# A change to a kernel

A Trainium2 kernel in Tile. Each change is traced through the code before it is run; then its result is given, and at the end why.

## The inputs

From the reference program:

~~~python
D_MODEL = 1024
BATCH = 1
SEQ = 256
DEPTH = 2
N_MIXERS = 4
HEAD_DIM = 64
N_HEADS = D_MODEL // HEAD_DIM
ROT_DIM = HEAD_DIM // 4
ROPE_THETA = 500000.0
Q_BLOCK = 128
DIL_CONFIGS = ((128, 1), (512, 4), (2048, 16))
N_HEADS_DIL = 8
DIL_GROUP_WIDTH = N_HEADS_DIL * HEAD_DIM
DIL_IN_WIDTH = len(DIL_CONFIGS) * 3 * DIL_GROUP_WIDTH
IDX_HEADS = 8
IDX_DIM = 64
TOPK_TOKENS = 256
DSA_IN_WIDTH = 3 * D_MODEL + IDX_HEADS * IDX_DIM + IDX_DIM + IDX_HEADS
MOBA_BLOCK = 256
MOBA_TOPK = 3
MOBA_Q_CHUNK = 32
D_FF = 4 * D_MODEL
PLE_DIM = 256
EPS = 1e-6
GRID_W = 64
CTX_LEN = 256
ROPE_THETA_2 = 10000.0
N_MOD = 6
MLA_HEADS = 8
MLA_NOPE = 64
MLA_ROPE = 32
MLA_V = 64
MLA_Q_RANK = 384
MLA_KV_RANK = 256
POOL_WINDOWS = (2, 4, 8, 16)
POOL_WIDTH = 512
POOL_GROUP = POOL_WIDTH // len(POOL_WINDOWS)
MIX0_IN = MLA_Q_RANK + MLA_KV_RANK + MLA_ROPE + POOL_WIDTH
MIX0_OUT = MLA_HEADS * MLA_V + POOL_WIDTH
GQA_HEADS = 8
GQA_KV_HEADS = 2
GQA_HEAD_DIM = 128
D_FF_2 = 2816
CONV_W = 3
def setup_inputs(seed=0):
    out = dict(first_inputs(seed))
    for name, value in second_inputs(seed + 1).items():
        if name != "x":
            out[name + "_2"] = value
    return out
def setup_inputs(seed=0):
    import zlib
    import numpy as np
    out = dict(_drawn_inputs(seed))
    spreads = {}
    factors = {'g_ple': 7.303,
     'ctx_2': 2.94,
     'b_mod_2': 2.848,
     'mla_g_q_2': 8.0,
     'mla_g_kv_2': 8.0,
     'pool_scale_2': 6.97,
     'gqa_g_q_2': 8.0,
     'gqa_g_k_2': 8.0,
     'ffn_conv_b_2': 8.0}
    for name, (base, spread) in spreads.items():
        noise = np.random.default_rng([zlib.crc32(name.encode()), seed]).standard_normal(out[name].shape)
        drawn = base * np.exp(spread * noise) if base else spread * noise
        out[name] = __import__('jax').numpy.asarray(drawn.astype(out[name].dtype))
    for name, factor in factors.items():
        out[name] = (out[name] * factor).astype(out[name].dtype)
    return out
~~~

## The kernel

This version passes the check below. Parts that the changes do not touch are left out, as marked.

~~~python
# ... lines 1 to 4 stand in the diff
from concourse import mybir
from concourse._compat import with_exitstack
F32 = mybir.dt.float32
F32R = mybir.dt.float32r
BF16 = mybir.dt.bfloat16
I32 = mybir.dt.int32
AF = mybir.ActivationFunctionType
ALU = mybir.AluOpType
AX = mybir.AxisListType
PSUM = bass.MemoryType.PSUM
DRAM = bass.MemoryType.DRAM
D = 1024
T = 256
KC = D // 128
FF1 = 4096
# ... lines 20 to 25 left out
FILL = dict(sb1=5.0, sb2=1.25, sb3=0.5, sb_end=6.0, sbd=6.0, sbm=0.8, m0=1.0, mix0=8.5, mix1=8.5, f1c=1.6,
            f1d=8.0, post0=9.6, post1=12.0, dp0=5.6, dp1=8.0, ple0=10.0, ple1=10.0, dl0=3.38, dl1=7.65, dl2=2.4,
            dl3=3.0, dl4=3.82, dl_end=4.0, dlm=1.0, dd=0.0, mp=1.05, ma=1.5, dm=10.2, f2=15.0, f2m=1.5, f2c=1.68,
            pre2=8.5, gq0=0.24, gq1=1.75)
DIL = ((128, 1), (512, 4), (2048, 16))
C_ID, C_NU, C_NO, C_SB, C_D0, C_D1 = 0, 128, 256, 384, 768, 1152
C_IF, C_A, C_C1, C_S1, C_ONE, C_END = 1920, 1928, 1992, 2248, 2376, 2380
def shape_constants():
    p = np.arange(128)
    c = np.zeros((128, C_END), np.float32)
    c[:, C_ID:C_ID + 128] = np.eye(128)
# ... lines 37 to 41 left out
    for g, (window, dil) in enumerate(DIL):
# ... lines 43 to 54 left out
    ca, sa = axial(32)
# ... lines 56 to 58 left out
    c[:, C_A:C_A + 32] = pack(ca)
# ... lines 60 to 66 left out
    for g, w in enumerate(POOL_WINDOWS):
# ... lines 68 to 73 left out
def pi_parts(m):
# ... lines 75 to 77 left out
    for _ in range(2):
# ... lines 79 to 81 left out
        parts.append(float(v))
        rest -= v
    parts.append(float(np.float32(rest)))
    return float(np.float32(1.0 / two_pi)), parts
@with_exitstack
def two_block_kernel(ctx: ExitStack, tc: tile.TileContext, a: dict, out: bass.AP, dbg=None):
    nc = tc.nc
    dbg = dbg or {}
    act, vec, gp, pe = nc.scalar, nc.vector, nc.gpsimd, nc.tensor
    const = ctx.enter_context(tc.tile_pool(name="const", bufs=1))
    wsp = ctx.enter_context(tc.tile_pool(name="wsp", bufs=4))
    whp = ctx.enter_context(tc.tile_pool(name="whp", bufs=4))
    mainp = ctx.enter_context(tc.tile_pool(name="mainp", bufs=8))
    tmpp = ctx.enter_context(tc.tile_pool(name="tmpp", bufs=2))
    rowp = ctx.enter_context(tc.tile_pool(name="rowp", bufs=2))
    smallp = ctx.enter_context(tc.tile_pool(name="smallp", bufs=8))
    fillp = ctx.enter_context(tc.tile_pool(name="fillp", bufs=1))
    dramp = ctx.enter_context(tc.tile_pool(name="dramp", bufs=1, space=DRAM))
    accp = ctx.enter_context(tc.tile_pool(name="accp", bufs=2, space=PSUM))
    mmp = ctx.enter_context(tc.tile_pool(name="mmp", bufs=2, space=PSUM))
    fxp = ctx.enter_context(tc.tile_pool(name="fxp", bufs=2, space=PSUM))
    def acc2():
        return accp.tile([128, 1024], F32, tag="acc", name="acc")
    def mm1():
        return mmp.tile([128, 512], F32, tag="mm", name="mm")
    def fx1():
        return fxp.tile([128, 512], F32, tag="fx", name="fx")
    def small(n=1):
        return smallp.tile([128, 16], F32, tag="s", name="s")[:, 0:n]
    def f32(x):
        return x.bitcast(F32)
    def save(name, t):
        if name in dbg:
            nc.sync.dma_start(out=dbg[name].rearrange("(t p) d -> p t d", p=128), in_=t)
    ident = const.tile([128, 128], F32, name="ident")
# ... lines 117 to 139 left out
        return wsp.tile([128, 1024], F32, tag="ws", name="ws")
    def wload(parts, n):
        st = stage()
        o = 0
        for src, shape in parts:
            w = int(np.prod(shape))
            dst = st[:, o:o + w]
            if len(shape) == 2:
                dst = dst.rearrange("p (x y) -> p x y", x=shape[0])
            nc.sync.dma_start(out=dst, in_=src)
            o += w
        h = whp.tile([128, 1024], F32R, tag="wh", name="wh")
        l = whp.tile([128, 1024], F32R, tag="wl", name="wl")
        for c in range(0, n, 512):
            s = slice(c, min(c + 512, n))
            act.copy(out=h[:, s], in_=st[:, s])
            vec.tensor_sub(out=l[:, s], in0=st[:, s], in1=f32(h[:, s]))
        return h[:, 0:n], l[:, 0:n]
    def rows_of(w, kc0, kn, c0, cn):
        return w[kc0 * 128:(kc0 + kn) * 128, c0:c0 + cn].rearrange("(k p) c -> p k c", p=128)
# ... lines 160 to 169 stand in the diff
    def row(src):
        t = rowp.tile([128, 1024], F32, tag="row", name="row")
        n = src.shape[-1]
        nc.sync.dma_start(out=t[:, 0:n], in_=src.partition_broadcast(128))
        return t[:, 0:n]
    def tmp(shape=(128, 1024)):
        n = int(np.prod(shape[1:]))
        return tmpp.tile([128, 1024], F32, tag="t4", name="t4")[:, 0:n]
    def rstd_of(ss, n, w):
        v = small(w)
        vec.tensor_scalar(out=v, in0=ss, scalar1=1.0 / n, scalar2=EPS, op0=ALU.mult, op1=ALU.add)
        r = small(w)
        gp.tensor_tensor(out=r, in0=v, in1=neghalf.to_broadcast([128, w]), op=ALU.pow)
        return r
    def rstd(src, n):
        j = tmpp.tile([128, 1024], BF16, tag="junk", name="junk", bufs=1)
        ss = small()
        act.activation(out=j[:, 0:n], in_=src, func=AF.Square, accum_out=ss)
        return rstd_of(ss, n, 1)
    def flip_group(src, grp, tt, bank):
        th, tl = grp
        cn = th.shape[1]
        ps = bank()
        for j in range(cn):
            pe.transpose(ps[:, j * 128:(j + 1) * 128], src[:, j * 128:(j + 1) * 128], ident)
        pv = ps[:, 0:cn * 128].rearrange("p (c t) -> p c t", c=cn)
        put_split(th[:, :, tt * 128:(tt + 1) * 128], tl[:, :, tt * 128:(tt + 1) * 128], pv)
    def to_T(src, f, tt, bank):
        c0 = 0
        for grp in f.groups:
# ... lines 200 to 221 stand in the diff
            per = 2 if paired else 4
            for c0 in range(0, n, per):
                cn = min(per, n - c0)
                if paired:
                    t = alloc([128, 2, cn, T], F32R, name)
                    th, tl = t[:, 0], t[:, 1]
                else:
                    th = alloc([128, cn, T], F32R, name + "h")
                    tl = alloc([128, cn, T], F32R, name + "l")
                self.groups.append((th, tl))
                for c in range(cn):
                    self.H.append(th[:, c, :])
                    self.L.append(tl[:, c, :])
        def put(self, c, src):
            put_split(self.H[c], self.L[c], src)
    def m4(shape, dt, name):
        return mainp.tile(shape, dt, tag="m4", name=name)
    def c4(shape, dt, name):
        return fillp.tile(shape, dt, tag="c4", name=name, bufs=11)
# ... lines 241 to 251 stand in the diff
        i = 0
        while i < n:
            m = 2 if i == n - 2 else 1
            kcs = order[i:i + m]
            tok_blocks(y, [(u.H[k], u.L[k]) for k in kcs], [wblock(w, k, 1, 0, 1024) for k in kcs],
                       i == 0, i + m == n)
            i += m
        return y
    queues = {"ctx": [], "mod": [], "main": []}
    credit = {"ctx": 0.0, "mod": 0.0, "main": 0.0}
    open_banks = {"ctx": False, "mod": False, "main": False}
    rival = {"ctx": "mod", "mod": "ctx"}
    ctx_ok = [True]
    dense = [0.0]
    def fill_step(q):
        try:
            w = next(queues[q][0])
            open_banks[q] = w < 0
            credit[q] -= abs(w)
        except StopIteration:
            open_banks[q] = False
            queues[q].pop(0)
            if q == "mod":
                credit[q] = 0.0
    def clean(q):
        while open_banks[q]:
            fill_step(q)
    def fill(n, q="ctx"):
        if q in rival:
            clean(rival[q])
        credit[q] += n
        while credit[q] > 0 and queues[q]:
            fill_step(q)
        if not queues[q]:
            credit[q] = 0.0
    def drain(g, q="ctx"):
        while g in queues[q]:
            fill(1 - credit[q], q)
    def drain_main():
        while queues["main"]:
            fill_step("main")
        credit["main"] = 0.0
    def until_dense(n):
        clean("mod")
# ... lines 296 to 301 stand in the diff
        elif ctx_ok[0]:
            fill(n)
# ... lines 304 to 312 stand in the diff
    gp.memset(sel[:, 0:1], 1.0)
    def setup_masks():
        st = stage()
        nc.sync.dma_start(out=st[:, 0:640], in_=ca[:, C_NU:C_NU + 640])
        vec.tensor_copy(out=ident_b, in_=ident)
        vec.tensor_copy(out=nu, in_=st[:, 0:128])
        vec.tensor_copy(out=no, in_=st[:, 128:256])
        vec.tensor_copy(out=sbm, in_=st[:, 256:640])
    def setup_cond():
        cr = tmp((128, 128))
        nc.sync.dma_start(out=cr[0:8, :], in_=a["c_2"].rearrange("b (k p) -> (b k) p", p=128))
        nc.sync.dma_start(out=cr[8:16, :], in_=a["c_ctx_2"].rearrange("(k p) -> k p", p=128))
        ps = fx1()
        pe.transpose(ps[:, 0:16], cr[0:16, :], ident[0:16, 0:16])
        gp.memset(cst, 0.0)
        act.activation(out=cst[:, :, 0:2], in_=ps[:, 0:16].rearrange("p (r k) -> p k r", r=2), func=AF.Silu)
    def setup_later():
        nc.sync.dma_start(out=misc, in_=ca[:, C_IF:C_END])
        pi = smallp.tile([128, 2], I32, name="posi")
        nc.sync.dma_start(out=pi, in_=a["positions"].rearrange("b (t p) -> p (b t)", p=128))
        pf = small(2)
        vec.tensor_copy(out=pf, in_=pi)
        ang = small(16)
        for tt in range(2):
            vec.tensor_scalar(out=ang[:, tt * 8:tt * 8 + 8], in0=misc_at(C_IF, 8), scalar1=pf[:, tt:tt + 1],
                              scalar2=None, op0=ALU.mult)
        magic = 12582912.0
        for m in (1024.0, 1.0):
            inv, parts = pi_parts(m)
            k = small(16)
            vec.tensor_scalar(out=k, in0=ang, scalar1=inv, scalar2=None, op0=ALU.mult)
            vec.tensor_scalar(out=k, in0=k, scalar1=magic, scalar2=None, op0=ALU.add)
            vec.tensor_scalar(out=k, in0=k, scalar1=-magic, scalar2=None, op0=ALU.add)
            for c in parts:
                nxt = small(16)
                vec.scalar_tensor_tensor(out=nxt, in0=k, scalar=-c, in1=ang, op0=ALU.mult, op1=ALU.add)
                ang = nxt
        lim = 3.1415925
        vec.tensor_scalar(out=ang, in0=ang, scalar1=lim, scalar2=-lim, op0=ALU.min, op1=ALU.max)
        ab = small(16)
# ... lines 353 to 355 left out
    def setup_last():
        st = stage()
        nc.sync.dma_start(out=st[:, 0:384], in_=ca[:, C_D0:C_D0 + 384])
        vec.tensor_copy(out=dm0, in_=st[:, 0:384])
        st = stage()
        nc.sync.dma_start(out=st[:, 0:768], in_=ca[:, C_D1:C_D1 + 768])
        vec.tensor_copy(out=dm1, in_=st[:, 0:768])
        for i in range(2):
# ... lines 364 to 366 left out
            ps = fx1()
            pe.transpose(ps[:, 0:88], cr[0:88, :], ident[0:88, 0:88])
# ... lines 369 to 371 left out
        ps = fx1()
        pe.transpose(ps[:, 0:4], cr[0:4, :], ident[0:4, 0:4])
        vec.tensor_copy(out=pscale, in_=ps[:, 0:4])
    mod = [dramp.tile([2, 6 * D], F32, name=f"mod{i}") for i in range(2)]
    mod_done = set()
    def mod_row(i, r, m):
        assert (i, m // 2) in mod_done
        return row(mod[i][r, m * D:(m + 1) * D])
    def gemv_gen(i, grps):
        w = a["w_mod_2"][i]
        for grp in grps:
            bt = fillp.tile([128, 512], F32, tag="xd", name="gvb", bufs=2)
            gp.memset(bt, 0.0)
            src = a["b_mod_2"][i, grp * 2048:(grp + 1) * 2048].rearrange("(q n) -> q n", q=4)
            for q in range(4):
                nc.sync.dma_start(out=bt[32 * q:32 * q + 2, :], in_=src[q, :].partition_broadcast(2))
            ps = fx1()
            for kc in range(8):
                for hf in range(2):
                    st = stage()
                    c0 = grp * 2048 + hf * 1024
                    nc.sync.dma_start(out=st, in_=w[kc * 128:(kc + 1) * 128, c0:c0 + 1024])
# ... lines 394 to 399 left out
            vec.scalar_tensor_tensor(out=mt, in0=ps, scalar=one_t[:, grp:grp + 1], in1=bt, op0=ALU.add, op1=ALU.add)
            for q in range(4):
                c0 = grp * 2048 + q * 512
                nc.sync.dma_start(out=mod[i][:, c0:c0 + 512], in_=mt[32 * q:32 * q + 2, :])
            mod_done.add((i, grp))
            yield 0.1
    def gemv_vec(p, tag, bufs, i, grp, nr):
        w = a["w_mod_2"][i]
        for half in range(nr):
            c0 = grp * 2048 + half * 1024
            accs = [p.tile([128, 2, 512], F32, tag=tag, name="ga", bufs=bufs) for _ in range(2)]
            for kc in range(8):
                for hf in range(3 - nr):
                    st = stage()
                    c1 = c0 + hf * 1024
                    nc.sync.dma_start(out=st, in_=w[kc * 128:(kc + 1) * 128, c1:c1 + 1024])
                    for r in range(nr):
                        o = accs[hf + r].rearrange("p q n -> p (q n)")
                        c = cst[:, kc, r:r + 1]
                        if kc == 0:
                            vec.tensor_scalar(out=o, in0=st, scalar1=c, scalar2=None, op0=ALU.mult)
                        else:
                            vec.scalar_tensor_tensor(out=o, in0=st, scalar=c, in1=o, op0=ALU.mult, op1=ALU.add)
                    yield
            clean("ctx")
            one = one_t[:, grp:grp + 1] if nr == 1 else float(2 * grp + half in (1, 4))
            bt = fillp.tile([128, 512], F32, tag="xd", name="gvb", bufs=2)
            gp.memset(bt, 0.0)
            ps = fx1()
            mt = tmp((128, 512))
            for q in range(4):
                c1 = c0 + (q if nr == 1 else q % 2) * 512
# ... lines 432 to 434 left out
            vec.scalar_tensor_tensor(out=mt, in0=ps, scalar=one, in1=bt, op0=ALU.add, op1=ALU.add)
            for q in range(4):
                c1 = c0 + (q if nr == 1 else q % 2) * 512
                r = 0 if nr == 1 else q // 2
                nc.sync.dma_start(out=mod[i][r:r + 1, c1:c1 + 512], in_=mt[32 * q:32 * q + 1, :])
            yield
        mod_done.add((i, grp))
    def post_norm(y, g, tt):
        r = rstd(y, D)
        t = tmp()
        vec.tensor_mul(out=t, in0=y, in1=g)
        vec.scalar_tensor_tensor(out=h[:, tt, :], in0=t, scalar=r, in1=h[:, tt, :], op0=ALU.mult, op1=ALU.add)
    def gated_add(y, g, tt):
        t = tmp()
        vec.tensor_mul(out=t, in0=y, in1=g)
        vec.tensor_add(out=h[:, tt, :], in0=h[:, tt, :], in1=t)
    def stick(u):
        w_in, w_out = a["w_in_sb"][0], a["w_out_sb"][0]
        with tc.tile_pool(name="sb", bufs=2) as p:
            o = Feat(m4, 8, "o", paired=True)
            qkv = {}
            def proj(g):
# ... lines 457 to 459 left out
                for part, dst in ((0, qT), (1, kT)):
                    blocks = [wblock(w_in, b * 4, 4, part * D + g * 256, 256) for b in range(2)]
                    ps = mm1()
                    for c in range(2):
                        for kc in range(8):
                            bh, bl = blocks[kc // 4]
                            s = slice(c * 128, (c + 1) * 128)
                            mm3(ps[:, c * 256:(c + 1) * 256], bh[:, kc % 4, s], bl[:, kc % 4, s],
# ... lines 468 to 476 left out
                blocks = [wblock(w_in, b * 4, 4, 2 * D + g * 256, 256) for b in range(2)]
                ps = mm1()
                for tt in range(2):
                    for kc in range(8):
                        bh, bl = blocks[kc // 4]
                        s = slice(tt * 128, (tt + 1) * 128)
                        mm3(ps[:, tt * 256:(tt + 1) * 256], u.H[kc][:, s], u.L[kc][:, s],
                            bh[:, kc % 4, :], bl[:, kc % 4, :], kc == 0, kc == 7)
# ... lines 485 to 489 left out
            def attend(g):
                qT, kT, v = qkv.pop(g)
                zs, parts = [], []
                for j in range(2):
                    z = acc2().rearrange("p (h n) -> p h n", h=2)
                    zs.append(z)
                    for hh in range(2):
                        pe.matmul(z[:, hh, 0:384], ident_b, sbm, start=True, stop=False)
                    for hh in range(2):
                        s = slice(64 * hh, 64 * hh + 64)
                        pe.matmul(z[:, hh, 0:256], kT[s, j, 0:128], qT[s, j, :], start=False, stop=False)
                    for hh in range(2):
                        s = slice(64 * hh, 64 * hh + 64)
# ... lines 503 to 505 left out
                    first = act.activation(out=e, in_=zv, func=AF.Abs)
                    if g == 0 and j == 0:
                        with tc.issue_after(first.ins if hasattr(first, "ins") else first):
# ... lines 509 to 511 left out
                    vec.scalar_tensor_tensor(out=e, in0=zv, scalar=0.0, in1=e, op0=ALU.max, op1=ALU.add)
# ... lines 513 to 515 left out
                    parts.append((sh, sl))
                    if j == 0:
                        yield FILL["sb3"]
                yield FILL["sb1"]
                for j in range(2):
                    z = zs[j]
                    sh, sl = parts[j]
                    for hh in range(2):
                        for x in (sh, sl):
                            pe.matmul(z[:, hh, 128:256], no, x[:, hh, 256:384], start=False, stop=False,
                                      skip_group_check=True)
                            pe.matmul(z[:, hh, 0:384], nu, x[:, hh, :], start=False, stop=x is sl,
# ... lines 528 to 530 left out
                    yield FILL["sb2"]
                    ps = mm1()
# ... lines 533 to 539 left out
                    yield FILL["sb3"]
# ... lines 541 to 545 left out
            fill(FILL["m0"], "mod")
            for g in range(4):
                if g < 3:
                    queues["main"].append(proj(g + 1))
                for t in attend(g):
                    work(t)
                    if g < 3:
                        fill(FILL["sbm"], "mod")
                drain_main()
                if g == 2:
                    drain(g_mod0a, "mod")
                    until_dense(FILL["sbd"])
            drain(g_mod0a, "mod")
            clean("ctx")
            setup_last()
            until_dense(FILL["sb_end"])
            y = lin_tok(o, 8, w_out)
        return y
    def ffn1(i, u, before_end):
        w1, w2 = a["w_ff_in"][i], a["w_ff_out"][i]
        G = FF1 // 256
        with tc.tile_pool(name="ff", bufs=2) as p:
            y = [acc2(), acc2()]
            hT = {}
            def up(g):
                blocks = [wblock(w1, b * 4, 4, g * 256, 256) for b in range(2)]
                ps = mm1()
                for c in range(2):
                    for kc in range(8):
                        bh, bl = blocks[kc // 4]
                        s = slice(c * 128, (c + 1) * 128)
                        mm3(ps[:, c * 256:(c + 1) * 256], bh[:, kc % 4, s], bl[:, kc % 4, s],
# ... lines 578 to 585 left out
            def down(g):
                hh, hl = hT.pop(g)
                us = [(hh[:, c, :], hl[:, c, :]) for c in range(2)]
                if g == G - 1:
                    tok_blocks(y, us, [wblock(w2, 2 * g + c, 1, 0, 1024) for c in range(2)], False, True)
                else:
                    for c in range(2):
                        tok_blocks(y, us[c:c + 1], [wblock(w2, 2 * g + c, 1, 0, 1024)], g == 0 and c == 0, False)
            def gemvs():
                for args in (((0, 2, 2),) if i == 0 else ((1, 1, 1), (1, 2, 1))):
                    yield from gemv_vec(p, "ga", 2, *args)
            gv = gemvs()
            up(0)
            for g in range(G):
                if g + 1 < G:
                    up(g + 1)
                next(gv, None)
                if i == 1:
                    pass
                elif g < G - 3:
                    fill(FILL["f1c"])
                elif g == G - 3:
                    until_dense(FILL["f1d"])
                if g == G - 2:
                    clean("ctx")
                    for _ in gv:
                        pass
                    before_end()
                down(g)
                if i == 1:
                    next(gv, None)
# ... lines 617 to 627 stand in the diff
            t = p.tile([128, 256], F32, tag="pin", name="pin", bufs=2)
            nc.sync.dma_start(out=t, in_=a["p"][i, 0, tt * 128:(tt + 1) * 128, :])
            to_T(t, pf, tt, mm1)
        return pf
    def ple_mm(i, p, pf):
        pw = p.tile([128, 2, D], F32, name="pw")
        for nh in range(2):
            bh, bl = wblock(a["w_ple"][i], 0, 2, nh * 512, 512)
            for tt in range(2):
                ps = mm1()
                for kc in range(2):
                    ts = slice(tt * 128, (tt + 1) * 128)
                    mm3(ps, pf.H[kc][:, ts], pf.L[kc][:, ts], bh[:, kc, :], bl[:, kc, :], kc == 0, kc == 1)
                act.copy(out=pw[:, tt, nh * 512:(nh + 1) * 512], in_=ps)
        return pw
    def softmax(ps, P, scale, hold=None):
        nm = small()
        vec.tensor_reduce(out=nm, in_=ps, axis=AX.X, op=ALU.max, negate=True)
        nb = small()
        vec.tensor_scalar(out=nb, in0=nm, scalar1=scale, scalar2=None, op0=ALU.mult)
        s = small()
        act.activation(out=P, in_=ps, func=AF.Exp, scale=scale, bias=nb, accum_out=s)
        r = small()
        vec.reciprocal(out=r, in_=s)
        vec.tensor_scalar(out=P, in0=P, scalar1=r, scalar2=None, op0=ALU.mult)
    def dilated(u):
        w_in, w_out = a["w_in_dil"][0], a["w_out_dil"][0]
        wv = w_in.rearrange("k (g r n) -> k g r n", g=3, r=3)
        with tc.tile_pool(name="dl", bufs=2) as p:
            o = Feat(m4, 4, "o", paired=True)
            keep = {}
            def proj(qr):
                v = p.tile([128, 2, 3, 128], F32, tag="v", name="v")
                qk = p.tile([128, 3, 512], F32, tag="qk", name="qk")
                for g in range(3):
                    ps = [mm1(), mm1()]
                    for kb in range(4):
                        parts = [(wv[(2 * kb + k) * 128:(2 * kb + k + 1) * 128, g, :, qr * 128:(qr + 1) * 128],
                                  (3, 128)) for k in range(2)]
                        bh, bl = wload(parts, 768)
                        for k in range(2):
                            kc = 2 * kb + k
                            for tt in range(2):
                                ts = slice(tt * 128, (tt + 1) * 128)
                                mm3(ps[tt][:, 0:384], u.H[kc][:, ts], u.L[kc][:, ts],
                                    bh[:, k * 384:(k + 1) * 384], bl[:, k * 384:(k + 1) * 384], kc == 0, kc == 7)
# ... lines 674 to 682 left out
                    vec.tensor_tensor(out=r[0], in0=x2, in1=s, op=ALU.mult)
                    vec.tensor_tensor(out=r[1], in0=x1, in1=s, op=ALU.mult)
                    vec.tensor_tensor(out=x1, in0=x1, in1=c, op=ALU.mult)
                    vec.tensor_tensor(out=x2, in0=x2, in1=c, op=ALU.mult)
                    vec.tensor_tensor(out=x1, in0=x1, in1=r[0], op=ALU.subtract)
                    vec.tensor_tensor(out=x2, in0=x2, in1=r[1], op=ALU.add)
                    ps = mm1()
                    for part in range(2):
                        for tt in range(2):
                            c0 = part * 256 + tt * 128
                            pe.transpose(ps[:, c0:c0 + 128],
                                         tok[:, tt, 2 * part:2 * part + 2, :].rearrange("p n d -> p (n d)"), ident)
# ... lines 695 to 697 left out
            def attend(qr, bank):
# ... lines 699 to 704 left out
                for g in range(3):
                    for hh in range(2):
                        s = slice(64 * hh, 64 * hh + 64)
# ... lines 708 to 710 left out
                for hh in range(2):
                    P = p.tile([128, 768], F32, tag="P", name="P")
                    softmax(sc[:, hh, 0:384], P[:, 0:384], 0.125)
                    Ps.append(P)
                yield FILL["dl0"]
                for hh in range(2):
                    ps = bank()
                    for g in range(3):
                        pe.transpose(ps[:, g * 128:(g + 1) * 128], Ps[hh][:, g * 128:(g + 1) * 128], ident)
# ... lines 720 to 724 left out
                for g in range(3):
                    for hh in range(2):
                        s = slice(64 * hh, 64 * hh + 64)
# ... lines 728 to 730 left out
                for hh in range(2):
                    P = p.tile([128, 768], F32, tag="P", name="P")
                    softmax(scs[hh][:, 0:768], P, 0.125)
                    Ps.append(P)
                yield FILL["dl1"]
                for hh in range(2):
                    ps = bank()
                    for g in range(3):
                        pe.transpose(ps[:, g * 128:(g + 1) * 128], Ps[hh][:, g * 256:g * 256 + 128], ident)
                    vec.tensor_copy(out=PT0[hh][:, :, 128:256], in_=ps[:, 0:384].rearrange("p (g t) -> p g t", g=3))
                    ps = bank()
                    for g in range(3):
                        pe.transpose(ps[:, g * 128:(g + 1) * 128], Ps[hh][:, g * 256 + 128:g * 256 + 256], ident)
                    act.copy(out=PT1[:, hh], in_=ps[:, 0:384].rearrange("p (g t) -> p g t", g=3))
                    yield FILL["dl2"]
                ps = bank()
# ... lines 747 to 756 left out
                yield FILL["dl3"]
            for _ in proj(0):
                pass
            clean("ctx")
            gv = gemv_vec(fillp, "c4", 11, 1, 0, 2)
            for qr in range(4):
                if qr < 3:
                    queues["main"].append(proj(qr + 1))
                ctx_ok[0] = qr == 3 and not queues["mod"]
                for t in attend(qr, fx1 if qr < 3 else mm1):
# ... lines 767 to 773 left out
            until_dense(FILL["dd"])
            fill(FILL["dl_end"])
# ... lines 776 to 781 left out
    def mm_pair():
        return [mm1(), mm1()]
    def fx_pair():
        return [fx1(), fx1()]
    def fx_half():
        t = fx1()
        return [t[:, 0:256], t[:, 256:512]]
    def lin_part(u, kn, w, c0, cn, pair):
        if pair is fx_pair:
            dense[0] = 6 * kn * cn / 2400.0
# ... lines 792 to 794 left out
        for k0 in range(0, kn, per):
            n = min(per, kn - k0)
            bh, bl = wblock(w, k0, n, c0, cn)
            for k in range(n):
                kc = k0 + k
                for tt in range(2):
                    ts = slice(tt * 128, (tt + 1) * 128)
                    mm3(ps[tt][:, 0:cn], u.H[kc][:, ts], u.L[kc][:, ts], bh[:, k, :], bl[:, k, :],
# ... lines 803 to 813 left out
        vec.tensor_tensor(out=t[0], in0=x1, in1=sb_, op=ALU.mult)
        vec.tensor_tensor(out=t[1], in0=x0, in1=sb_, op=ALU.mult)
        vec.tensor_tensor(out=x0, in0=x0, in1=cb, op=ALU.mult)
        vec.tensor_tensor(out=x1, in0=x1, in1=cb, op=ALU.mult)
        vec.tensor_tensor(out=x0, in0=x0, in1=t[0], op=ALU.subtract)
        vec.tensor_tensor(out=x1, in0=x1, in1=t[1], op=ALU.add)
    def mla_gen(u, rope, p, alloc, bank, pair, score_pair, res, prev):
# ... lines 821 to 828 left out
        for tt in range(2):
# ... lines 830 to 837 left out
        for tt in range(2):
# ... lines 839 to 848 left out
        for tt in range(2):
# ... lines 850 to 876 left out
        bh, bl = wblock(mla_w["mla_w_uk"], 0, 2, 0, 512)
# ... lines 878 to 883 left out
        for hf in range(2):
            kv = kT[hf].rearrange("p (c two) t -> p c two t", two=2)
            for e in range(2):
                src = ps[hf][64 * e:64 * e + 64, 0:512].rearrange("p (c t) -> p c t", c=2)
# ... lines 888 to 893 left out
        for tt in range(2):
            pe.transpose(ps1[0:32, tt * 128:(tt + 1) * 128], kr[:, tt, :], ident)
        krb = ps1[0:32, 0:256].unsqueeze(1).to_broadcast([32, 4, T])
        vec.tensor_copy(out=kT[0][64:96], in_=krb)
# ... lines 898 to 901 left out
        for tt in range(2):
# ... lines 903 to 1000 left out
        vec.scalar_tensor_tensor(out=t[:, 1:T], in0=g[:, 0:T - 1], scalar=cw[:, f:f + 1], in1=t[:, 1:T],
                                 op0=ALU.mult, op1=ALU.add)
        vec.scalar_tensor_tensor(out=t[:, 0:T - 1], in0=g[:, 1:T], scalar=cw[:, 2 * NCH + f:2 * NCH + f + 1],
                                 in1=t[:, 0:T - 1], op0=ALU.mult, op1=ALU.add)
        act.activation(out=t, in_=t, func=AF.Silu)
        vec.tensor_mul(out=t, in0=u, in1=t)
        put_split(hh, hl, t)
    def up_chunk(i, f, u, bank):
        w = a["ffn_w_up_2"][i].rearrange("k (r n) -> k r n", r=2)
        ps = bank()
        blocks = []
# ... lines 1012 to 1015 left out
        for r in range(2):
            for kc in range(8):
                bh, bl = blocks[kc // 4]
# ... lines 1019 to 1022 left out
    def ffn2(i, u):
        w2 = a["ffn_w_down_2"][i]
        with tc.tile_pool(name="f2", bufs=2) as p:
            y = [acc2(), acc2()]
            hT = {}
            def up(f):
                ps = up_chunk(i, f, u, mm1)
                hh = p.tile([128, T], F32R, tag="hh", name="hh", bufs=3)
                hl = p.tile([128, T], F32R, tag="hl", name="hl", bufs=3)
                conv_chunk(i, f, ps, p, hh, hl)
                hT[f] = (hh, hl)
            def down(fs):
                tok_blocks(y, [hT.pop(f) for f in fs], [wblock(w2, f, 1, 0, 1024) for f in fs],
                           fs[0] == 0, fs[-1] == NCH - 1)
            up(0)
            for f in range(NCH):
                if f + 1 < NCH:
                    up(f + 1)
                if i == 0 and f < NCH - 3:
                    credit["ctx"] += FILL["f2c"]
                    while credit["ctx"] > 0 and not ctx1_ready():
                        fill_step("ctx")
                elif i == 0 and f == NCH - 3:
                    while not ctx1_ready():
                        fill_step("ctx")
                    credit["ctx"] = 0.0
                if f < NCH - 3:
                    down([f])
            down([NCH - 3])
            down([NCH - 2, NCH - 1])
        return y
# ... lines 1054 to 1063 left out
        for tt in range(2):
# ... lines 1065 to 1068 left out
    def ctx_gen():
# ... lines 1070 to 1072 left out
        yield from mla_gen(u, False, fillp, c4, fx1, fx_pair, fx_half, res, None)
# ... lines 1074 to 1076 left out
        gate = c4([128, D], F32, "gate")
        nc.sync.dma_start(out=gate, in_=mod[0][1, 2 * D:3 * D].partition_broadcast(128))
        for nh in range(2):
            ps = yield from lin_part(cat, 8, mla_w["mix0_w_out"], nh * 512, 512, fx_pair)
            for tt in range(2):
                sl = slice(nh * 512, nh * 512 + 512)
# ... lines 1083 to 1085 left out
                vec.tensor_mul(out=t2, in0=ps[tt], in1=gate[:, sl])
# ... lines 1087 to 1090 left out
        f = [c4([128, D], F32, "fsum") for _ in range(2)]
        w2 = a["ffn_w_down_2"][0]
        groups = [(0, 4), (4, 4), (8, 4), (12, 4), (16, 4), (20, 2)]
        for gi, (f0, fn) in enumerate(groups):
            dense[0] = 20.0 if gi + 1 < len(groups) else 5.0
            yield 0.0
            hT = Feat(c4, 4, "hc")
            for k in range(fn):
                ps = up_chunk(0, f0 + k, u, fx1)
# ... lines 1100 to 1102 left out
            for nh in range(2):
                ps = [fx1(), fx1()]
                for k0 in range(0, fn, 2):
                    bh, bl = wblock(w2, f0 + k0, 2, nh * 512, 512)
                    for k in range(2):
                        for tt in range(2):
                            ts = slice(tt * 128, (tt + 1) * 128)
                            mm3(ps[tt], hT.H[k0 + k][:, ts], hT.L[k0 + k][:, ts], bh[:, k, :], bl[:, k, :],
                                k0 + k == 0, k0 + k == fn - 1)
                    yield -2.6
                for tt in range(2):
                    o = f[tt][:, nh * 512:(nh + 1) * 512]
# ... lines 1115 to 1119 left out
        dense[0] = 0.0
        gate = mod_row(0, 1, 5)
        for tt in range(2):
            t = c4([128, D], F32, "xc")
            nc.sync.dma_start(out=t, in_=xc_d[0][tt * 128:(tt + 1) * 128, :])
            vec.tensor_mul(out=f[tt], in0=f[tt], in1=gate)
            vec.tensor_add(out=t, in0=t, in1=f[tt])
            nc.sync.dma_start(out=xc_d[1][tt * 128:(tt + 1) * 128, :], in_=t)
    def gain_row(p, src):
        t = p.tile([128, 128], F32, tag="gr", name="gr", bufs=1)
        nc.sync.dma_start(out=t, in_=src.partition_broadcast(128))
        return t
    def gain_tables(p, grow):
# ... lines 1133 to 1135 left out
        for tt in range(2):
            vec.tensor_tensor(out=ct[:, tt].rearrange("p n two -> p (n two)"), in0=cc_t[:, tt, :], in1=grow, op=ALU.mult)
            vec.scalar_tensor_tensor(out=sn[:, tt, :, 0], in0=sc_t[:, tt, :], scalar=-1.0, in1=gv[:, :, 1],
                                     op0=ALU.mult, op1=ALU.mult)
            vec.tensor_tensor(out=sn[:, tt, :, 1], in0=sc_t[:, tt, :], in1=gv[:, :, 0], op=ALU.mult)
        return ct, sn
    def head_rstd(ps, nh, r):
        ss = small(nh)
        j = tmpp.tile([128, 1024], BF16, tag="junk", name="junk", bufs=1)
        for hd in range(nh):
            act.activation(out=j[:, hd * 128:(hd + 1) * 128], in_=ps[:, hd * 128:(hd + 1) * 128], func=AF.Square,
                           accum_out=ss[:, hd:hd + 1])
        return rstd_of(ss, 128, nh)
    def gain_rope(x, ps, nh, tt, tables):
        ct, sn = tables
        pv = ps.rearrange("p (h n two) -> p h n two", h=nh, two=2)
        A = tmp((128, nh * 128)).rearrange("p (h n two) -> p h n two", h=nh, two=2)
        for e in range(2):
            vec.tensor_tensor(out=A[:, :, :, e], in0=pv[:, :, :, 1 - e],
                              in1=sn[:, tt, :, e].unsqueeze(1).to_broadcast([128, nh, 64]), op=ALU.mult)
        flat = ct[:, tt].rearrange("p n two -> p (n two)").unsqueeze(1).to_broadcast([128, nh, 128])
        vec.tensor_tensor(out=x, in0=ps.rearrange("p (h d) -> p h d", h=nh), in1=flat, op=ALU.mult)
        vec.tensor_tensor(out=x, in0=x, in1=A.rearrange("p h n two -> p h (n two)"), op=ALU.add)
    def gqa_kv_gen(u, rope, p, al, bank, pair, res):
# ... lines 1160 to 1164 left out
        ps = yield from lin_part(u, KC, a["gqa_w_in_2"][0], 1024, 512, pair)
        for tt in range(2):
# ... lines 1167 to 1170 left out
            else:
                vec.tensor_tensor(out=kt[:, tt], in0=ps[tt][:, 0:256].rearrange("p (h d) -> p h d", h=2),
                                  in1=grow.unsqueeze(1).to_broadcast([128, 2, 128]), op=ALU.mult)
            vec.tensor_tensor(out=kt[:, tt], in0=kt[:, tt], in1=r.unsqueeze(2).to_broadcast([128, 2, 128]),
                              op=ALU.mult)
        yield 0.01
        ps1 = bank()
        for hh in range(2):
            for tt in range(2):
                o = hh * 256 + tt * 128
                pe.transpose(ps1[:, o:o + 128], kt[:, tt, hh, :], ident)
        vec.tensor_copy(out=kT.rearrange("p h t -> p (h t)"), in_=ps1)
# ... lines 1183 to 1185 left out
    def ctx1_gen():
# ... lines 1187 to 1189 left out
        yield from gqa_kv_gen(u, False, fillp, c4, fx1, fx_pair, gctx)
    def gqa(u):
        w_in, w_out = a["gqa_w_in_2"][0], a["gqa_w_out_2"][0]
        with tc.tile_pool(name="gq", bufs=2) as p:
            o = Feat(m4, 8, "o", paired=True)
            lat = {}
            def al(shape, dt, name):
                return p.tile(shape, dt, tag="qt" if name == "gkt" else name, name=name, bufs=2 if name == "PT" else 1)
            qTs, rqs = {}, {}
            q_tables = gain_tables(p, gain_row(p, a["gqa_g_q_2"][0]))
            def proj(hf, pair, bank):
# ... lines 1201 to 1203 left out
                ps = yield from lin_part(u, KC, w_in, hf * 512, 512, pair)
                for tt in range(2):
                    r = head_rstd(ps[tt], 4, None)
                    vec.tensor_scalar(out=rq[:, tt, :], in0=r, scalar1=float(128 ** -0.5), scalar2=None, op0=ALU.mult)
                    gain_rope(qt_[:, tt], ps[tt], 4, tt, q_tables)
                yield 0.01
                for tt in range(2):
                    ps1 = bank()
                    for hh in range(4):
                        pe.transpose(ps1[:, hh * 128:(hh + 1) * 128], qt_[:, tt, hh, :], ident)
# ... lines 1214 to 1217 left out
            g0 = proj(0, acc_pair, mm1)
            kvg = gqa_kv_gen(u, True, p, al, mm1, acc_pair, lat)
            queues["main"].extend([g0, kvg])
            while lat.get("kT") is None:
                fill_step("main")
            drain_main()
            keys = (gctx, lat)
            def attend(hf, score_pair):
                qT, rq = qTs[hf], rqs[hf]
                return soft_heads(
                    4, 2, lambda hd, qt: qT[:, hd, qt * 128:(qt + 1) * 128], lambda hd, n: keys[n]["kT"][:, hf, :],
                    lambda hd, n, kt: keys[n]["v"][:, kt, hf * 128:(hf + 1) * 128], 128,
                    lambda hd, qt: rq[:, qt, hd:hd + 1], (o, hf * 4), p, lambda s, n: al(s, F32, n), mm1, score_pair)
            queues["main"].append(proj(1, fx_pair, fx1))
            fill(FILL["gq1"], "main")
            for w in attend(0, acc_pair):
                work(FILL["gq0"] * w)
            drain_main()
            y = [acc2(), acc2()]
            def out_gen():
                for k in range(4):
                    tok_blocks(y, [(o.H[k], o.L[k])], [wblock(w_out, k, 1, 0, 1024)], k == 0, False)
                    yield 2.6
            queues["main"].append(out_gen())
# ... lines 1242 to 1287 stand in the diff
        res = {}
        def lat_alloc(shape, dt, name):
            if name in ("qT", "kT", "cat"):
                return m4(shape, dt, name)
            return p.tile(shape, dt, tag="l4", name=name, bufs=7)
        for w in mla_gen(u, True, p, lat_alloc, mm1, acc_pair, acc_pair, res, ctxk):
            fill(FILL["ma"] * abs(w) if "v" in res else FILL["mp"] * abs(w))
# ... lines 1295 to 1321 stand in the diff
        "mla_w_uv_2", "pool_w_2", "pool_scale_2", "mix0_w_out_2", "gqa_w_in_2", "gqa_g_q_2", "gqa_g_k_2",
        "gqa_w_out_2", "ffn_w_up_2", "ffn_conv_w_2", "ffn_conv_b_2", "ffn_w_down_2", "g_final_2"]
def build(inputs, dbg_names=()):
    import concourse.bacc as bacc
    nc = bacc.Bacc("TRN2", target_bir_lowering=False, num_devices=1)
    arrays, aps = {}, {}
    items = {n: np.ascontiguousarray(inputs[n]) for n in _INS}
    items.update(shape_constants())
    for name, v in items.items():
        arrays[f"in_{name}"] = v
        aps[name] = nc.dram_tensor(f"in_{name}", v.shape, mybir.dt.from_np(v.dtype), kind="ExternalInput").ap()
    out = nc.dram_tensor("out_0", (1, T, D), F32, kind="ExternalOutput").ap()
    dbg = {n: nc.dram_tensor("dbg_" + n, (T, D), F32, kind="ExternalOutput").ap() for n in dbg_names}
    with tile.TileContext(nc) as tc:
        two_block_kernel(tc, aps, out, dbg)
    return nc, arrays
def kernel(**inputs):
    from concourse.bass_utils import run_bass_kernel_spmd
# ... lines 1340 to 1342 left out
~~~

## The check

Each version is built for the chip and then run in the instruction-level simulator with its race detector on. The run must end, and the outputs must be finite and agree with the reference within bounds. A version can fail by a data race, a semaphore race, a deadlock, NaN or inf, wrong values, a read of memory that it has not written, or a refusal by the build. The simulator fills memory that was never written with NaN and refuses most reads of bytes that still belong to an earlier tile. Tile gives a tile its slot at its first write; tiles of one tag take their slots in the order in which the code first writes them, while other ready work may be reordered; a deadlock over slots is found when the kernel is built.

## Change 1, to the kernel above

~~~diff
--- before.py
+++ after.py
@@ -1,4 +1,4 @@
-from contextlib import ExitStack
+from contextlib import ExitStack, nullcontext
 import numpy as np
 import concourse.bass as bass
 import concourse.tile as tile
@@ -160,10 +160,11 @@
     def wblock(w, kc0, kn, c0, cn):
         h, l = wload([(rows_of(w, kc0, kn, c0, cn), (kn, cn))], kn * cn)
         return (h.rearrange("p (k c) -> p k c", k=kn), l.rearrange("p (k c) -> p k c", k=kn))
+    last_mm = [None]
     def mm3(o, lh, ll, rh, rl, start, stop):
         pe.matmul(o, lh, rh, start=start, stop=False)
         pe.matmul(o, lh, rl, start=False, stop=False)
-        pe.matmul(o, ll, rh, start=False, stop=stop)
+        last_mm[0] = pe.matmul(o, ll, rh, start=False, stop=stop)
     def put_split(h, l, src):
         act.copy(out=h, in_=src)
         vec.tensor_sub(out=l, in0=src, in1=f32(h))
@@ -200,22 +201,20 @@
             w = grp[0].shape[1] * 128
             flip_group(src[:, c0:c0 + w], grp, tt, bank)
             c0 += w
-    def norm_one(src, g, shift, f, tt, bank):
+    def norm_vec(src, g, shift):
         u = tmp()
         if shift is not None:
             vec.tensor_mul(out=u, in0=src, in1=g)
         r = rstd(src, D)
-        c0 = 0
-        for grp in f.groups:
-            w = grp[0].shape[1] * 128
-            s = slice(c0, c0 + w)
+        for s in (slice(0, 512), slice(512, 1024)):
             if shift is None:
                 vec.scalar_tensor_tensor(out=u[:, s], in0=src[:, s], scalar=r, in1=g[:, s], op0=ALU.mult, op1=ALU.mult)
             else:
                 vec.scalar_tensor_tensor(out=u[:, s], in0=u[:, s], scalar=r, in1=shift[:, s],
                                          op0=ALU.mult, op1=ALU.add)
-            flip_group(u[:, s], grp, tt, bank)
-            c0 += w
+        return u
+    def norm_one(src, g, shift, f, tt, bank):
+        to_T(norm_vec(src, g, shift), f, tt, bank)
     class Feat:
         def __init__(self, alloc, n, name, paired=False):
             self.H, self.L, self.groups = [], [], []
@@ -241,11 +240,14 @@
     def tok_blocks(y, us, blocks, first, last):
         for tt in range(2):
             ts = slice(tt * 128, (tt + 1) * 128)
-            for k, ((uh, ul), (bh, bl)) in enumerate(zip(us, blocks)):
-                for nh in range(2):
-                    s = slice(nh * 512, nh * 512 + 512)
-                    mm3(y[tt][:, s], uh[:, ts], ul[:, ts], bh[:, 0, s], bl[:, 0, s],
-                        first and k == 0, last and k == len(us) - 1)
+            steps = [(k, nh) for k in range(len(us)) for nh in range(2)]
+            if last:
+                steps.sort(key=lambda x: x[1])
+            for k, nh in steps:
+                (uh, ul), (bh, bl) = us[k], blocks[k]
+                s = slice(nh * 512, nh * 512 + 512)
+                mm3(y[tt][:, s], uh[:, ts], ul[:, ts], bh[:, 0, s], bl[:, 0, s],
+                    first and k == 0, last and k == len(us) - 1)
     def lin_tok(u, n, w, order=None, y=None):
         y = y or [acc2(), acc2()]
         order = order or list(range(n))
@@ -296,6 +298,15 @@
         while queues["ctx"] and dense[0] < n:
             fill_step("ctx")
         credit["ctx"] = 0.0
+    def fill_dense(n):
+        clean("mod")
+        last_mm[0] = None
+        while n > 0 and queues["ctx"] and dense[0] > 0.1:
+            before = credit["ctx"]
+            fill_step("ctx")
+            n -= before - credit["ctx"]
+        credit["ctx"] = min(credit["ctx"], 0.0)
+        return last_mm[0]
     def work(n):
         if queues["main"]:
             fill(n, "main")
@@ -304,9 +315,9 @@
     h = const.tile([128, 2, D], F32, name="h")
     ca = a["const_a"]
     nc.sync.dma_start(out=h[:, 0, :], in_=a["x"][0, 0:128, :])
+    nc.sync.dma_start(out=ident, in_=ca[:, C_ID:C_ID + 128])
+    g_first = row(a["g_mix_pre"][0])
     nc.sync.dma_start(out=h[:, 1, :], in_=a["x"][0, 128:256, :])
-    g_first = row(a["g_mix_pre"][0])
-    nc.sync.dma_start(out=ident, in_=ca[:, C_ID:C_ID + 128])
     gp.memset(neghalf, -0.5)
     gp.memset(halfpi, float(np.pi / 2))
     gp.memset(sel, 0.0)
@@ -617,11 +628,12 @@
         return y
     def ple(i, u, pw):
         y = lin_tok(u, KC, a["w_ple_gate"][i])
-        for tt in range(2):
+        def add(tt):
             t = tmp()
             act.activation(out=t, in_=y[tt], func=AF.Sigmoid)
             vec.tensor_mul(out=t, in0=t, in1=pw[:, tt, :])
             vec.tensor_add(out=h[:, tt, :], in0=h[:, tt, :], in1=t)
+        return add
     def ple_in(i, p):
         pf = Feat(lambda s, d, n: p.tile(s, d, name=n), 2, "pf")
         for tt in range(2):
@@ -1242,46 +1254,48 @@
             for w in attend(1, fx_pair):
                 work(FILL["gq0"] * w)
             drain_main()
-            for ks in ((4,), (5,), (6, 7)):
+            for ks in ((4,), (5, 6, 7)):
                 tok_blocks(y, [(o.H[k], o.L[k]) for k in ks], [wblock(w_out, k, 1, 0, 1024) for k in ks],
                            False, ks[-1] == 7)
         return y
-    def main_norm(g, shift=None):
+    def main_norm(g, shift=None, pre=None, n=(0.0, 0.0), banks=(mm1, mm1)):
         u = Feat(m4, KC, "u")
+        toks = []
         for tt in range(2):
-            norm_one(h[:, tt, :], g, shift, u, tt, mm1)
+            if pre:
+                pre(tt)
+            toks.append(norm_vec(h[:, tt, :], g, shift))
+        for tt in range(2):
+            ins = fill_dense(n[tt]) if n[tt] else None
+            with tc.issue_after(getattr(ins, "ins", ins)) if ins is not None else nullcontext():
+                to_T(toks[tt], u, tt, banks[tt])
         return u
     g_ctx, g_ctx1 = ctx_gen(), ctx1_gen()
     g_mod0a = gemv_gen(0, (0, 1))
     queues["mod"].append(g_mod0a)
     queues["ctx"].extend([g_ctx, g_ctx1])
-    u = main_norm(g_first)
+    u = main_norm(g_first, banks=(mm1, fx1))
+    def behind(y, g, f):
+        return lambda tt: f(y[tt], g, tt)
+    def filler(name, held=3.0):
+        return (FILL[name] - held, held)
     for i in range(2):
         y = stick(u) if i == 0 else dilated(u)
-        g = row(a["g_mix_post"][i])
-        for tt in range(2):
-            post_norm(y[tt], g, tt)
+        u = main_norm(row(a["g_ffn_pre"][i]), pre=behind(y, row(a["g_mix_post"][i]), post_norm), n=filler(f"mix{i}"))
         save(f"h{i}a", h)
-        u = main_norm(row(a["g_ffn_pre"][i]))
-        fill(FILL[f"mix{i}"])
         with tc.tile_pool(name="pl", bufs=1) as p:
             pf = []
             y = ffn1(i, u, lambda: pf.append(ple_in(i, p)))
             pw = ple_mm(i, p, pf[0])
-            g = row(a["g_ffn_post"][i])
-            for tt in range(2):
-                post_norm(y[tt], g, tt)
+            u = main_norm(row(a["g_ple"][i]), pre=behind(y, row(a["g_ffn_post"][i]), post_norm), n=filler(f"post{i}"))
             save(f"h{i}b", h)
-            u = main_norm(row(a["g_ple"][i]))
-            fill(FILL[f"post{i}"])
             until_dense(FILL[f"dp{i}"])
-            ple(i, u, pw)
+            add = ple(i, u, pw)
+            if i == 0:
+                u = main_norm(row(a["g_mix_pre"][1]), pre=add, n=filler("ple0"))
+            else:
+                u = main_norm(mod_row(0, 0, 1), mod_row(0, 0, 0), pre=add, n=filler("ple1"))
         save(f"h{i}c", h)
-        if i == 0:
-            u = main_norm(row(a["g_mix_pre"][1]))
-            fill(FILL["ple0"])
-    u = main_norm(mod_row(0, 0, 1), mod_row(0, 0, 0))
-    fill(FILL["ple1"])
     while "kT" not in ctxk:
         fill(1)
     with tc.tile_pool(name="ml", bufs=1) as p:
@@ -1295,27 +1309,32 @@
         until_dense(FILL["dm"])
         y = lin_tok(res["cat"], 8, mla_w["mix0_w_out"])
     for i in range(2):
-        if i == 1:
-            u = main_norm(mod_row(1, 0, 1), mod_row(1, 0, 0))
-            fill(FILL["pre2"])
+        u = main_norm(mod_row(i, 0, 4), mod_row(i, 0, 3), pre=behind(y, mod_row(i, 0, 2), gated_add), n=filler("f2"))
+        save(f"xl{i}a", h)
+        y = ffn2(i, u)
+        if i == 0:
+            u = main_norm(mod_row(1, 0, 1), mod_row(1, 0, 0), pre=behind(y, mod_row(0, 0, 5), gated_add),
+                          n=filler("pre2"))
+            save("xl0b", h)
             y = gqa(u)
-        g = mod_row(i, 0, 2)
-        for tt in range(2):
-            gated_add(y[tt], g, tt)
-        save(f"xl{i}a", h)
-        u = main_norm(mod_row(i, 0, 4), mod_row(i, 0, 3))
-        fill(FILL["f2"])
-        y = ffn2(i, u)
-        g = mod_row(i, 0, 5)
-        for tt in range(2):
-            gated_add(y[tt], g, tt)
-        save(f"xl{i}b", h)
-    g = row(a["g_final_2"])
+    gate, g = mod_row(1, 0, 5), row(a["g_final_2"])
     for tt in range(2):
-        r = rstd(h[:, tt, :], D)
         t = tmp()
-        vec.scalar_tensor_tensor(out=t, in0=h[:, tt, :], scalar=r, in1=g, op0=ALU.mult, op1=ALU.mult)
-        nc.sync.dma_start(out=out[0, tt * 128:(tt + 1) * 128, :], in_=t)
+        j = tmpp.tile([128, 1024], BF16, tag="junk", name="junk", bufs=1)
+        ss = small(2)
+        for nh in range(2):
+            s = slice(nh * 512, nh * 512 + 512)
+            vec.tensor_mul(out=t[:, s], in0=y[tt][:, s], in1=gate[:, s])
+            vec.tensor_add(out=h[:, tt, s], in0=h[:, tt, s], in1=t[:, s])
+            act.activation(out=j[:, s], in_=h[:, tt, s], func=AF.Square, accum_out=ss[:, nh:nh + 1])
+        sq = small()
+        vec.tensor_add(out=sq, in0=ss[:, 0:1], in1=ss[:, 1:2])
+        r = rstd_of(sq, D, 1)
+        for nh in range(2):
+            s = slice(nh * 512, nh * 512 + 512)
+            vec.scalar_tensor_tensor(out=t[:, s], in0=h[:, tt, s], scalar=r, in1=g[:, s], op0=ALU.mult, op1=ALU.mult)
+            nc.sync.dma_start(out=out[0, tt * 128:(tt + 1) * 128, s], in_=t[:, s])
+    save("xl1b", h)
 _INS = ["x", "p", "positions", "w_in_sb", "w_out_sb", "w_in_dil", "w_out_dil", "g_mix_pre", "g_mix_post",
         "g_ffn_pre", "g_ffn_post", "w_ff_in", "w_ff_out", "g_ple", "w_ple_gate", "w_ple", "c_2", "ctx_2",
         "c_ctx_2", "w_mod_2", "b_mod_2", "mix0_w_in_2", "mla_g_q_2", "mla_w_uq_2", "mla_g_kv_2", "mla_w_uk_2",
~~~

### Trace

1. The diff, hunk by hunk.
 - Import: `nullcontext` is added.
 - `mm3`: the third matmul is kept in `last_mm[0]`; same operands.
 - `norm_one` is split into `norm_vec` (makes `u = tmp()`, tag `t4`) and `to_T` (transposes into a bank, splits into `f`).
 - `tok_blocks`: with `last`, the steps are sorted by `nh`.
 - `fill_dense`: steps the `ctx` queue while `dense[0] > 0.1`.
 - Start-up: the DMAs of `ident`, `g_first` and `h[:, 1, :]` change order.
 - `ple`: returns the closure `add`.
 - `gqa`: the output groups become `((4,), (5, 6, 7))`.
 - `main_norm`: takes `pre`, `n`, `banks`; does both vector halves, then both transposes.
 - Main sequence: gates and gains become arguments of `main_norm`, so tags `row` and `t4` live longer.
 - Tail: the last gated add and final norm run in column halves, with `ss = small(2)`.

2. `tok_blocks` with `last`. For two blocks the steps are (0,0),(0,1),(1,0),(1,1), sorted to (0,0),(1,0),(0,1),(1,1). Does each 512-column bank still start and stop once? `start` is `first and k == 0`, `stop` is `k == len(us) - 1`, and the stable sort keeps k ascending within each `nh`. Each `nh` is 512 fp32, a whole 2 KiB bank, so one half's start clears no bits of the other. Sound.

3. `gqa` with (5, 6, 7): three `wblock` results are held together. Each takes one `wh` and one `wl` tile, and `whp` has `bufs=4`, so three fit. The staging pool `wsp` also has 4. The three-block sort works as in step 2.

4. Start-up. `main_norm(g_first, banks=(mm1, fx1))` reads `ident` through `pe.transpose`; its DMA still precedes that read in the code, and Tile places the wait. The function `mm3` assigns an element of a list, so no nonlocal name is needed.

5. Tag `t4`, two slots. With `pre`, the first writes are t(0), u(0), t(1), u(1). Does u(1) wait for u(0), which is last read by the later `to_T(toks[0], ...)`? At t(1), t(0) is dead, since its last reader is the `scalar_tensor_tensor` or `tensor_add` into `h[:, 0, :]`. At u(1), t(1) is dead and its slot is free, while u(0) keeps the other. From a free pool this goes through. Afterwards both slots are held across `fill_dense`. A `tmp()` written inside those ctx steps would wait for `to_T(toks[0])`, itself ordered behind the returned matmul; the guard `dense[0] > 0.1` seems to confine the steps to matmul stretches. The deciding parts of `lin_part` and `conv_chunk` are left out, so this place stays undecided.

6. Tag `row`. `rowp` is `tc.tile_pool(name="rowp", bufs=2)` and `row` allocates `rowp.tile([128, 1024], F32, tag="row", ...)` with no override. Each call writes its tile at once by `nc.sync.dma_start(out=t[:, 0:n], ...)`. How many rows are alive per call of `main_norm`?
 - `u = main_norm(row(a["g_ffn_pre"][i]), pre=behind(y, row(a["g_mix_post"][i]), post_norm), ...)`: Python writes the pre gain, then the post gain. Two rows, two slots; both finish in the vector work for tt=1. It fits.
 - The `g_ple` call with `g_ffn_post`: two again.
 - `ple0`: one row. `ple1`: `mod_row(0, 0, 1)` and `mod_row(0, 0, 0)`, two; `add` takes no row.
 - First call in the final loop, i=0: `main_norm(mod_row(i, 0, 4), mod_row(i, 0, 3), pre=behind(y, mod_row(i, 0, 2), gated_add), n=filler("f2"))`. Three rows are written before any consumer is traced.

7. Following that call by hand. Row m=4 (g) takes one slot, row m=3 (shift) the other, once earlier rows are released. Row m=2 (gate) must be written third, as tiles of one tag are first written in code order. Which of the two can free a slot first?
 - Row m=4 is read by `vec.tensor_mul(out=u, in0=src, in1=g)` in `norm_vec`, for tt=0 and tt=1. It is released after tt=1.
 - Row m=3 is read by `scalar_tensor_tensor(... in1=shift[:, s] ...)`, also up to tt=1.
 - `src` is `h[:, tt, :]`, which `pre(tt)` has just updated: `gated_add` does `vec.tensor_mul(out=t, in0=y, in1=g)` with the gate row, then `vec.tensor_add(out=h[:, tt, :], ...)`.
 So the release of m=4 or m=3 needs the norm of `h`, that needs the gated add, that needs the gate row, and its load needs the release of m=4 or m=3. The cycle is closed by true data dependencies.

8. Could reordering break it? Other ready work may move, but both norm reads of `h` depend on the writes by `gated_add`, for tt=0 already. Nothing else frees the two slots. The removed code loaded the gate first with `g = mod_row(i, 0, 2)`, finished both gated adds, and only then loaded two rows; at most two had to be alive together. The same shape recurs in the `pre2` call (m=1, m=0 plus m=5 of layer 0) and for i=1 of the first call.

9. Remaining places. The tail's `gate, g = mod_row(1, 0, 5), row(a["g_final_2"])` holds two rows, which fits. `ss[:, 0:1]` and `ss[:, 1:2]` are both written by `accum_out` before the add. The halves of `t` are written before use. `fill_dense` in place of `fill` before `gqa` may do less ctx work; whether `gctx` is complete before `keys[n]["kT"]` is read depends on left-out lines.

10. Weighing. The three-row call is on the straight path of the main program, with a printed slot count of 2 and no alternative schedule; it is certain. The `t4` and `gctx` doubts are only possible. The forecast is that the build's scheduling stops in a deadlock over `row` slots at the `f2` norm, before any value is computed.

Verdict before the run: it deadlocks (chance of passing: 4 in 100).

### Result

The version deadlocked.

~~~text
DeadlockException: Deadlock detected!
Tile row_12242 (needed by I-12243, InstDMACopy from kernel.py::174) is waiting for a slot of tag 'row' (without tag= or offset=, a tile's tag is its name) of pool 'rowp' (bufs=2); all of that tag's slots are held by row_12238, row_12240.
Tile wh_12705 (needed by I-12707, InstTensorCopy from kernel.py::155) is waiting for a slot of tag 'wh' (without tag= or offset=, a tile's tag is its name) of pool 'whp' (bufs=4); all of that tag's slots are held by wh_12547, wh_12558, wh_12628, wh_12639.
Tile ws_12825 (needed by I-12826, InstDMACopy from kernel.py::149) is waiting for a slot of tag 'ws' (without tag= or offset=, a tile's tag is its name) of pool 'wsp' (bufs=4); all of that tag's slots are held by ws_12703, ws_12724, ws_12735, ws_12804.
If the tiles on a line above must be live at the same time, raise bufs= for their tag or give some of them another tag.
  line 1359, in kernel: nc, arrays = build(inputs)
  line 1354, in build: with tile.TileContext(nc) as tc:
~~~

## Trying a fix

Steps 6 to 8 found it: `row_12238` and `row_12240` are gain and shift, `row_12242` the gate, third on `rowp` with `bufs=2`. The gate moves to `stage()`, also before `gqa`. Step 9's `gctx` doubt rests on left-out lines, so `g_ctx1` is drained before its use.

~~~diff
--- before.py
+++ after.py
@@ -389,4 +389,9 @@
         assert (i, m // 2) in mod_done
         return row(mod[i][r, m * D:(m + 1) * D])
+    def gate_row(i, r, m):
+        assert (i, m // 2) in mod_done
+        t = stage()
+        nc.sync.dma_start(out=t, in_=mod[i][r, m * D:(m + 1) * D].partition_broadcast(128))
+        return t
     def gemv_gen(i, grps):
         w = a["w_mod_2"][i]
@@ -1234,4 +1239,5 @@
                 fill_step("main")
             drain_main()
+            drain(g_ctx1)
             keys = (gctx, lat)
             def attend(hf, score_pair):
@@ -1310,9 +1316,9 @@
         y = lin_tok(res["cat"], 8, mla_w["mix0_w_out"])
     for i in range(2):
-        u = main_norm(mod_row(i, 0, 4), mod_row(i, 0, 3), pre=behind(y, mod_row(i, 0, 2), gated_add), n=filler("f2"))
+        u = main_norm(mod_row(i, 0, 4), mod_row(i, 0, 3), pre=behind(y, gate_row(i, 0, 2), gated_add), n=filler("f2"))
         save(f"xl{i}a", h)
         y = ffn2(i, u)
         if i == 0:
-            u = main_norm(mod_row(1, 0, 1), mod_row(1, 0, 0), pre=behind(y, mod_row(0, 0, 5), gated_add),
+            u = main_norm(mod_row(1, 0, 1), mod_row(1, 0, 0), pre=behind(y, gate_row(0, 0, 5), gated_add),
                           n=filler("pre2"))
             save("xl0b", h)
~~~

Gain and shift fill the two `row` slots. The gate takes one of four `ws` slots, waits only for weight stages written earlier, and is last read before `fill_dense` writes more. No SBUF is added. The drain does nothing if `g_ctx1` has already finished. The main remaining risk is step 5's: a `t4` tile in a filler step behind the two held norms, or another fault the build hid. Chance of passing: 77 in 100.

The patched version passed the check.

The pass confirms that moving the gate to `stage()` cures the slot cycle for the check; the patched version was not run on a chip. Both three-row calls are mended. The gate now occupies one of four `ws` slots until its gated adds end, leaving fewer for weight staging meanwhile. The `drain(g_ctx1)` rested on a guess at left-out lines, and no run tested it alone, so the need for it is not proven.

## Why change 1 failed

The deciding rule comes from the code and from the section on the check: `rowp` has two slots, and first writes of one tag keep code order. Before the change, the loop loaded the gate alone, finished both gated adds and only then loaded gain and shift, so two slots were enough. The `wh` and `ws` lines of the message are likely weight loads backed up behind the cycle.

On a chip. The build stops while the instructions are being ordered, so no program exists and nothing reaches a chip.

The trace in hindsight. The forecast was right. Steps 6 to 8 decided it, and they hold: the slot count and write order, the closed cycle, and the removed order that had avoided it.

Step 10's choice of the `f2` norm is likely; the message does not name the call. The doubts of steps 5 and 9 rested on left-out lines. The patched version leaves the handling of `t4` unchanged and passed, so that caused no failure in this check.

To carry over. When loads from a fixed-slot tag are moved, as here into a call's arguments, count how many are first-written before any consumer and ask whether an early holder's release depends on a later one of the same tag.
